# A change to a kernel

A Trainium2 kernel in raw Bass for eight cores. Each change is traced through the code before it is run; then its result is given, and at the end why.

## The inputs

From the reference program:

~~~python
D_MODEL = 1024
BATCH = 1
SEQ = 1024
DEPTH = 1
CHUNK = 64
LEFT_CHUNKS = 8
BAND = (LEFT_CHUNKS + 1) * CHUNK
REL_CLIP = 128
REL_TABLE = CHUNK + REL_CLIP
RWKV_HEAD_DIM = 64
RWKV_WIDTH = D_MODEL
RWKV_HEADS = RWKV_WIDTH // RWKV_HEAD_DIM
DECAY_LORA = 64
ICLR_LORA = 64
GATE_LORA = 160
RWKV_IN = 3 * RWKV_WIDTH + DECAY_LORA + ICLR_LORA + GATE_LORA
ATT_HEAD_DIM = 64
ATT_WIDTH = D_MODEL
ATT_HEADS = ATT_WIDTH // ATT_HEAD_DIM
IN_WIDTH = RWKV_IN + 3 * ATT_WIDTH + 2 * D_MODEL
MEM_TOKENS = 256
MEM_HEADS = 4
MEM_WIDTH = D_MODEL // 2
MEM_HEAD_DIM = MEM_WIDTH // MEM_HEADS
FFN_HIDDEN = ((8 * D_MODEL) // 3 + 255) // 256 * 256
NORM_EPS = 1e-6
GROUP_NORM_EPS = 64e-5
MASK_VALUE = -1e30
kernel_name = "hybrid_rwkv7_chunkattn_gated_block"
_drawn_inputs = setup_inputs
def setup_inputs(seed: int = 0) -> dict:
    key = jax.random.key(seed)
    ks = iter(jax.random.split(key, 48))
    def nrm(shape, scale):
        return jax.random.normal(next(ks), shape, jnp.float32) * scale
    def gain(width=D_MODEL):
        return 1.0 + nrm((DEPTH, width), 0.02)
    L = DEPTH
    return {
        "x": nrm((BATCH, SEQ, D_MODEL), 1.0),
        "mem": nrm((BATCH, MEM_TOKENS, D_MODEL), 1.0),
        "g_pre_mix": gain(),
        "g_post_mix": gain(),
        "w_in": nrm((L, D_MODEL, IN_WIDTH), D_MODEL ** -0.5),
        "shift_mix": jax.random.uniform(next(ks), (L, RWKV_IN), jnp.float32),
        "decay_base": jax.random.uniform(next(ks), (L, RWKV_WIDTH), jnp.float32, -6.0, -1.0),
        "decay_up": nrm((L, DECAY_LORA, RWKV_WIDTH), DECAY_LORA ** -0.5),
        "iclr_base": nrm((L, RWKV_WIDTH), 0.5),
        "iclr_up": nrm((L, ICLR_LORA, RWKV_WIDTH), ICLR_LORA ** -0.5),
        "gate_up": nrm((L, GATE_LORA, RWKV_WIDTH), GATE_LORA ** -0.5),
        "key_norm_scale": 0.85 + nrm((L, RWKV_WIDTH), 0.02),
        "key_iclr_scale": 1.0 + nrm((L, RWKV_WIDTH), 0.02),
        "bonus_scale": nrm((L, RWKV_HEADS, RWKV_HEAD_DIM), 0.1),
        "lnx_w": gain(RWKV_WIDTH),
        "lnx_b": nrm((L, RWKV_WIDTH), 0.02),
        "rel_bias": nrm((L, ATT_HEADS, REL_TABLE), 0.1),
        "w_branch_a": nrm((L, RWKV_WIDTH, D_MODEL), RWKV_WIDTH ** -0.5),
        "w_branch_b": nrm((L, ATT_WIDTH, D_MODEL), ATT_WIDTH ** -0.5),
        "w_out": nrm((L, D_MODEL, D_MODEL), D_MODEL ** -0.5),
        "g_pre_cross": gain(),
        "g_post_cross": gain(),
        "g_mem": gain(),
        "w_q_mem": nrm((L, D_MODEL, MEM_WIDTH), D_MODEL ** -0.5),
        "w_kv_mem": nrm((L, D_MODEL, 2 * MEM_WIDTH), D_MODEL ** -0.5),
        "w_o_mem": nrm((L, MEM_WIDTH, D_MODEL), MEM_WIDTH ** -0.5),
        "g_pre_ffn": gain(),
        "g_post_ffn": gain(),
        "w_ffn_in": nrm((L, D_MODEL, 2 * FFN_HIDDEN), D_MODEL ** -0.5),
        "w_ffn_out": nrm((L, FFN_HIDDEN, D_MODEL), FFN_HIDDEN ** -0.5),
    }
def setup_inputs(seed=0):
    import zlib
    import numpy as np
    out = dict(_drawn_inputs(seed))
    spreads = {}
    factors = {'g_post_mix': 3.771,
     'key_norm_scale': 3.572,
     'key_iclr_scale': 3.351,
     'lnx_w': 3.913,
     'lnx_b': 3.724,
     'rel_bias': 5.006,
     'g_pre_cross': 4.537,
     'g_post_cross': 12.656,
     'g_mem': 2.949,
     'g_pre_ffn': 3.923,
     'g_post_ffn': 26.455}
    for name, (base, spread) in spreads.items():
        noise = np.random.default_rng([zlib.crc32(name.encode()), seed]).standard_normal(out[name].shape)
        drawn = base * np.exp(spread * noise) if base else spread * noise
        out[name] = __import__('jax').numpy.asarray(drawn.astype(out[name].dtype))
    for name, factor in factors.items():
        out[name] = (out[name] * factor).astype(out[name].dtype)
    return out
~~~

## The kernel

This version passes the check below. Parts that the changes do not touch are left out, as marked.

~~~python
from contextlib import ExitStack
import numpy as np
import concourse.bass as bass
from concourse import mybir
F32 = mybir.dt.float32
F32R = mybir.dt.float32r
ALU = mybir.AluOpType
ACT = mybir.ActivationFunctionType
AX = mybir.AxisListType
P = 128
CORES = 8
D = 1024
SEQ = 1024
KT = D // P
NT = SEQ // P
HALF = 512
PAIRS = D // P
C = 64
NC = SEQ // C
OWN = SEQ - P
N = 64
# ... lines 22 to 25 left out
BAND = BANDT * P
# ... lines 27 to 30 left out
MEM = 256
MH = 4
FFN = 2816
FFT = FFN // P
FN = 352
EXP_HALF = 0.6065306597126334
EPS = 1e-6
GN_EPS = 64e-5
# ... lines 39 to 52 left out
Q_PRE = PAIRS * PP
# ... lines 54 to 59 left out
BLOCK_ORDER = [(name, i) for i in range(PAIRS) for name in PAIR_BLOCKS]
# ... lines 61 to 66 left out
RAWS, SPLITS = 2, 2
SQRT_SET, SIGMOID_SET, EXP_SET, SILU_SET = "sqrt_and_others", "sigmoid_and_others", "natural_log_exp_and_others", "silu_and_others"
# ... lines 69 to 89 left out
PLACES = {f"seq{n}": ["0"] for n in range(1, 15)}
# ... lines 91 to 107 left out
    scan, after = 1 <= i <= PAIRS, i >= 2
# ... lines 109 to 132 left out
    def sb(self, name, shape, dt=F32, ctx=None):
        return (ctx or self.ctx).enter_context(self.nc.sbuf_tensor(name, shape, dt))
    def sem(self, *names):
        found = [self.ctx.enter_context(self.nc.semaphore(n)) for n in names]
        return found if len(found) > 1 else found[0]
# ... lines 138 to 143 left out
        e.ident = e.consts[:, C_ID:C_ID + P]
# ... lines 145 to 148 left out
        e.sgate = e.sb("sig_gate", [P, 2, P])
        e.yb = e.sb("att_out", [P, PAIRS, P])
        e.sg = e.sb("gates", [P, 2, D])
        e.mem_k, e.mem_v = (e.sb(n, [P, SEQ]) for n in ("mem_k", "mem_v"))
        e.psum = ctx.enter_context(nc.psum_tensor("banks", [P, 8 * HALF], F32))
        e.ps = [e.psum[:, b * HALF:(b + 1) * HALF] for b in range(8)]
# ... lines 155 to 174 left out
        junk = e.sb("squares", [P, D], ctx=ctx)
        st = e.sb("stats", [P, 2, NT], ctx=ctx)
        ext = e.sb("ext", [2 * PAIRS, EXT], ctx=ctx)
        x_in = [e.sem(f"x_in{i}") for i in range(NT)]
        par_in, rel_in, squared, ms_made, sd_made, rs_made, x_normed, transposed, hi_made, lo_made, ext_made = e.sem(
            "par_in", "rel_in", "squared", "ms_made", "sd_made", "rs_made", "x_normed", "transposed", "hi_made", "lo_made", "ext_made")
        bank = lambda kt: e.ps[kt % 8]
        cols = lambda g: slice(g * HALF, (g + 1) * HALF)
# ... lines 183 to 268 left out
    done = sum(n for at, n in LEVELS_AT.items() if at < slot)
    return range(done, done + LEVELS_AT.get(slot, 0))
def mix_phase(e, mix):
    nc, d = e.nc, e.d
    sb = lambda name, shape, dt=F32: e.sb(name, shape, dt, mix)
# ... lines 274 to 296 left out
    st = sb("state", [P, 2, N])
    kT, vT, mask = (sb(n, [P, BAND]) for n in ("att_k", "att_v", "att_mask"))
    pr, bias = (sb(n, [P, 2, BAND]) for n in ("probs", "bias"))
    Bm = pr[:].rearrange("p j c -> p (j c)")[:, 0:SEQ].rearrange("p (t m) -> p t m", m=P)
    wide = lambda t: (t if isinstance(t, bass.AP) else t[:]).rearrange("p n k -> p (n k)")
    pT = [wide(T)[:, 0:BAND], wide(FA)[:, 0:BAND]]
    vtm = sb("att_v_tok", [P, BANDT, P])
    qT = sb("att_q", [P, P])
    top, less_top, sums, parts = (sb(n, [P, 2]) for n in ("att_max", "att_less_max", "att_sums", "att_parts"))
# ... lines 306 to 310 left out
    each = lambda ap, n: ap.rearrange("p (c t) -> p c t", t=1).broadcast_to([P, ap.shape[1], n])
# ... lines 312 to 345 left out
        for place in PLACES[name]:
            eng.wait_ge(filled[place], counts[place, name, i])
    def taken_out(eng, name, i):
        for place in PLACES[name]:
            eng.wait_ge(emptied[place], counts[place, name, i])
    def product_done(eng, name, i):
        place = PLACES[name][-1]
# ... lines 353 to 418 left out
        tt = nc.gpsimd.tensor_tensor
# ... lines 420 to 476 left out
    def _(pe):
        mm, tr = nc.tensor.matmul, nc.tensor.transpose
# ... lines 479 to 496 left out
        def step(name, i):
# ... lines 498 to 593 left out
            elif name in ("TV", "TB", "TQ", "TK"):
                src = {"TB": bt, "TK": kt_, "TQ": kq, "TV": vz}[name]
# ... lines 596 to 707 left out
    def _(act):
        go = nc.scalar.activation
# ... lines 710 to 726 left out
        def last_pair(name, i):
            part = int(name[-1]) if name[-1].isdigit() else 0
# ... lines 729 to 746 left out
        def scan(name, i):
            place = PLACES[name][0]
            filled_with(act, name, i)
            if name == "A":
                for q in range(BLK):
                    part = slice(q * B32, (q + 1) * B32)
# ... lines 753 to 769 left out
        def next_pair(name, i):
# ... lines 771 to 784 left out
            elif name in ("up0", "up1"):
                part = int(name[2])
# ... lines 787 to 847 left out
        def memory(name, i):
            part = int(name[-1]) if name[-1].isdigit() else 0
# ... lines 850 to 913 left out
    def _(vec):
        tt, ts, stt = nc.vector.tensor_tensor, nc.vector.tensor_scalar, nc.vector.scalar_tensor_tensor
        def shift(dst, mix_, name, i):
            src = two_of(name)
# ... lines 918 to 931 left out
        def last_pair(name, i):
            if name == "sc":
                vec.wait_ge(bias_masked, i)
                filled_with(vec, name, i)
                for j, place in ((0, U_), (1, "0")):
                    b = BANKS_OF[place][0]
                    nc.vector.tensor_tensor_reduce(out=pr[:, j], in0=e.psum[:, b * HALF:b * HALF + BAND], in1=bias[:, j], scale=1.0, scalar=-3e38, op0=ALU.add, op1=ALU.max,
                                                   accum_out=top[:, j:j + 1]).then_inc(emptied[place], 1)
# ... lines 940 to 968 left out
        def memory(name, i):
            part = int(name[-1]) if name[-1].isdigit() else 0
# ... lines 971 to 985 left out
        def levels(i, slot):
# ... lines 987 to 989 left out
            for s in cleared_at(slot):
                below, pairs = B32 - 1 - s, s // 2 + 1
                W = W_lane[:, 0:below * pairs].rearrange("p (i c) -> p i c", c=pairs)
                row = T_lane[:, s:s + 1, 0:pairs].broadcast_to([P, below, pairs])
# ... lines 994 to 997 left out
        def scan(name, i):
# ... lines 999 to 1007 left out
            elif name == "B":
                filled_with(vec, name, i)
                tt(Bs[:], by_chunk(two_of(name)), many(const(C_LOW, C), NB), ALU.mult).then_inc(emptied[T_], 1)
            elif name == "own":
                filled_with(vec, name, i)
                upto = const(C_UPEQ, C).rearrange("p (j a t) -> p j a t", j=1, a=1).broadcast_to([P, 2, 2, C])
                src = two_of(name).rearrange("p (j a t) -> p j a t", j=2, t=C)[:, :, 0:2]
                tt(own[:], src, upto, ALU.mult).then_inc(emptied[X_], 1)
# ... lines 1016 to 1026 left out
            elif name == "X32":
                filled_with(vec, name, i)
                ts(X32[:], by_chunk(two_of(name))[:, :, 0:B32], -1.0, None, ALU.mult).then_inc(emptied[T_], 1)
            elif name == "KE":
                filled_with(vec, name, i)
                taken_out(vec, "TK", i)
                tt(by_head(Km), by_head(Km), two_of(name).rearrange("p (j c k) -> p j c k", j=2, k=N), ALU.subtract).then_inc(emptied[X_], 1)
            elif name == "ownK":
                filled_with(vec, name, i)
                tt(Kr[:], own[:, :, 1], by_bank(two_of(name))[:, :, 0:C], ALU.subtract).then_inc(emptied[U_], 1)
            elif name == "ownQ":
                filled_with(vec, name, i)
                tt(Gr[:], by_bank(rt[:, (i - 1) % 2]), by_bank(two_of(name))[:, :, 0:C], ALU.subtract).then_inc(emptied[T_], 1)
            elif name == "QE":
                filled_with(vec, name, i)
                tt(GT[:].rearrange("p h c k -> p (h c) k"), many(const(C_EYE, N), NB), by_chunk(two_of(name)), ALU.subtract).then_inc(emptied[U_], 1)
            elif name == "H":
                filled_with(vec, name, i)
                scale = lam[:, (i - 1) % 3].rearrange("p (c h k) -> p h c k", h=2, k=1).broadcast_to([P, 2, NT, N])
                tt(H[:], two_of(name).rearrange("p (h c k) -> p h c k", h=2, k=N), scale, ALU.mult).then_inc(emptied[X_], 1)
        ts(om[:], e.par[:], -1.0, 1.0, ALU.mult, ALU.add).then_inc(om_made, 1)
# ... lines 1048 to 1076 left out
                if 1 <= i <= PAIRS:
                    levels(i, slot)
                for name in states[1:]:
                    state(name, i)
UNITS = [("wa", 8), ("wo", 8), ("cq", 4), ("co", 4)]
# ... lines 1082 to 1091 stand in the diff
    after = {}
    for k, u in enumerate(SPLIT_UNITS):
        if k >= SPLIT_RING:
            used = max([SPLIT_UNITS[k - SPLIT_RING]] + [w for w in WHOLE_UNITS if w <= u - RING])
            after.setdefault(used, []).append(k)
    return after
# ... lines 1098 to 1105 stand in the diff
        sb = lambda name, shape, dt=F32: e.sb(f"tail_{name}", shape, dt, ctx)
        ring = sb("w_ring", [P, RING, 2 * HALF])
# ... lines 1108 to 1137 stand in the diff
        width_of = lambda u: 2 * (FN if FFN_UNITS[0] <= u < FFN_UNITS[1] else HALF)
        def low_made(eng, k):
            eng.wait_ge(w_lo, k + 1)
        @block.sync
        def _(sp):
            def unit(u):
                if u >= RING:
                    if u - RING in WHOLE_UNITS:
                        sp.wait_ge(u_done, u - RING + 1)
                    else:
                        low_made(sp, SPLIT_UNITS.index(u - RING))
                f0, f1 = FFN_UNITS
                if f0 <= u < f1:
                    sp.dma_start(ring[:, u % RING, 0:2 * FN], d["ffn_units"][u - f0]).then_inc(u_in[u % RING], 16)
                else:
# ... lines 1153 to 1161 stand in the diff
            def unit(u, banks, lhs, width, kts, first, last_kt):
                to = e.ps[banks][:, 0:width]
                if u in WHOLE_UNITS:
                    pe.wait_ge(u_in[u % RING], 16 * (u // RING + 1))
                    for n, kt in enumerate(kts):
                        last = mm(to, lhs(kt), ring[:, u % RING, n * width:(n + 1) * width], start=kt == first, stop=kt == last_kt)
                else:
                    k = SPLIT_UNITS.index(u)
                    low_made(pe, k)
                    for n, kt in enumerate(kts):
                        hi, lo = lhs(kt)
                        w_high, w_low = (w[:, k % SPLIT_RING, n * width:(n + 1) * width] for w in (whi, wlo))
                        mm(to, hi, w_high, start=kt == first, stop=False)
# ... lines 1175 to 1186 stand in the diff
                        pe.wait_ge(ready, before + steps * (k // 4 + 1))
# ... lines 1188 to 1230 stand in the diff
                    pe.wait_ge(hidT_lo, n - 1)
                for k, t in enumerate(new_tiles(n)):
                    last = tr(e.ps[4 + n % 2][:, k * P:(k + 1) * P], hid[:, t * P:(t + 1) * P], e.ident)
                last.then_inc(hidT_mm, 1)
            for n in range(FFN // FN):
                if n >= 2:
                    pe.wait_ge(hid_made, n - 1)
# ... lines 1238 to 1252 stand in the diff
            def load_rows(rows, done):
                for n in rows:
                    act.dma_start(rowg[:, n % ROW_PLACES], bass.AP(tensor=d["g_rows"].tensor, offset=n * D, ap=[[0, P], [1, D]])).then_inc(done, 16)
            def split(k):
                u = SPLIT_UNITS[k]
                act.wait_ge(u_in[u % RING], 16 * (u // RING + 1))
# ... lines 1259 to 1343 stand in the diff
            def split(k):
                u = SPLIT_UNITS[k]
# ... lines 1346 to 1378 stand in the diff
            ts(gst[:, 0], gst[:, 0], -1.0 / N, None, ALU.mult).then_inc(gn, 1)
            gn_done("mean")
            tt(heads(y[:]), heads(y[:]), each(gst[:, 0], N), ALU.add).then_inc(gn, 1)
            gn_done("center")
# ... lines 1383 to 1442 stand in the diff
                vec.wait_ge(hidT_copied, n + 1)
# ... lines 1444 to 1466 stand in the diff
def units_of(w, width=HALF):
# ... lines 1468 to 1473 stand in the diff
    c[:, C_ID:C_ID + P] = r == t
    c[:, C_LOW:C_LOW + C] = t[:, :C] < r % C
    c[:, C_UPEQ:C_UPEQ + C] = r % C <= t[:, :C]
    c[:, C_EYE:C_EYE + N] = r % N == np.arange(N)[None, :]
# ... lines 1478 to 1481 left out
def inverse_start():
    row, pair = np.arange(B32)[:, None], np.arange(B32 // 2)[None, :]
    lanes = [row == 2 * pair + lane % B32 // NB for lane in range(P)]
    return np.stack(lanes).reshape(P, B32 * B32 // 2).astype(np.float32)
def attention_mask(core):
    row, col = np.arange(P)[:, None], np.arange(BAND)[None, :]
    seen = (col >= row // CH * CH) & (col < LEFT + (row // CH + 1) * CH) & (core * P + P - BAND + col >= 0)
    return np.where(seen, 0.0, MASKED).astype(np.float32)
def lay_out(i):
    a = {k: v[0] for k, v in i.items()}
    win = a["w_in"]
    cols = lambda s, n: win[:, s:s + n]
    base = 3 * D + 288
    r, k, v = (blocks_of(cols(n * D, D)) for n in range(3))
    aq, ak, av = (blocks_of(cols(base + n * D, D)) for n in range(3))
    lora = np.zeros((D, LORA_BLOCKS * P), win.dtype)
    lora[:, 0:288] = cols(3 * D, 288)
    by_name = {"k": k, "r": r, "v": v, "ak": ak, "av": av, "aq": aq}
# ... lines 1500 to 1506 stand in the diff
    gate_up[0], gate_up[1, :32] = a["gate_up"][:P], a["gate_up"][P:]
    lora_up = np.concatenate([a["decay_up"], a["iclr_up"]]).reshape(P, PAIRS, P).transpose(1, 0, 2)
    sm = a["shift_mix"]
    rows = np.stack([sm[0:D], sm[D:2 * D], sm[2 * D:3 * D], a["decay_base"], a["iclr_base"], a["key_norm_scale"], a["key_iclr_scale"], a["bonus_scale"].reshape(-1)])
# ... lines 1511 to 1538 left out
~~~

## The check

Each version is built for the chip and then run in the instruction-level simulator with its race detector on. The run must end, and the outputs must be finite and agree with the reference within bounds. A version can fail by a data race, a semaphore race, a deadlock, NaN or inf, wrong values, a read of memory that it has not written, or a refusal by the build. The simulator fills memory that was never written with NaN and refuses most reads of bytes that still belong to an earlier tile.

## Change 1, to the kernel above

~~~diff
--- before.py
+++ after.py
@@ -1082,10 +1082,11 @@
 UNITS += [(f"f{n}{s}", 4) for n in range(FFN // FN) for s in "gu"] + [("fd", FFT)]
 FIRST = {name: sum(k for _, k in UNITS[:n]) for n, (name, _) in enumerate(UNITS)}
 LAST = {name: FIRST[name] + k for name, k in UNITS}
+MIDDLE = {name: FIRST[name] + k // 2 for name, k in UNITS}
 N_UNITS = sum(k for _, k in UNITS)
 FFN_UNITS = (FIRST["f0g"], FIRST["fd"])
 RING, SPLIT_RING = 9, 4
-WHOLE = ("co",)
+WHOLE = ("cq", "co")
 SPLIT_UNITS = [u for name, k in UNITS if name not in WHOLE for u in range(FIRST[name], FIRST[name] + k)]
 WHOLE_UNITS = [u for name, k in UNITS if name in WHOLE for u in range(FIRST[name], FIRST[name] + k)]
 def splits_after():
@@ -1098,8 +1099,9 @@
 SPLITS_AFTER = splits_after()
 (ROW_LNW, ROW_LNB, ROW_POST_MIX, ROW_PRE_CROSS, ROW_POST_CROSS, ROW_PRE_FFN, ROW_POST_FFN) = range(7)
 GAIN_ROWS, ROW_PLACES = 7, 5
-NORM_ROWS = [n % ROW_PLACES for n in (ROW_POST_MIX, ROW_PRE_CROSS, ROW_POST_CROSS, ROW_PRE_FFN, ROW_POST_FFN)]
-GN_STEPS = ["sum", "mean", "center", "square", "var", "ms", "rs", "scale", "gain", "add"]
+GN_STEPS = ["sum", "mean", "center", "square", "var", "scale", "gain", "add"]
+(NORM_POST_MIX, NORM_PRE_CROSS, NORM_POST_CROSS, NORM_PRE_FFN, NORM_POST_FFN) = range(5)
+EARLY_DOWN = 4
 def tail_phase(e):
     nc, d = e.nc, e.d
     with ExitStack() as ctx:
@@ -1108,30 +1110,38 @@
         whi, wlo = (sb(n, [P, SPLIT_RING, 2 * HALF], F32R) for n in ("w_high", "w_low"))
         rowg = sb("gain_rows", [P, ROW_PLACES, D])
         x, tmp, mixed = (sb(n, [P, D]) for n in ("x_own", "scaled_rows", "merged"))
-        junk = tmp
+        both_gains, x_gained = sb("both_gains", [P, D]), sb("x_gained", [P, D])
         sg = e.sg
-        ahi, alo = (sb(n, [P, 2, KT, P], F32R) for n in ("act_high", "act_low"))
+        ahi, alo = (sb(n, [P, KT, P], F32R) for n in ("act_high", "act_low"))
+        hT = sb("cross_in_T", [P, KT, P])
         km, vm = e.mem_k[:].rearrange("p (h t) -> p h t", h=MH), e.mem_v[:].rearrange("p (t n) -> p t n", t=2)
-        q, qT, oT = sb("cross_q", [P, MH * P]), sb("cross_q_T", [P, MH, P]), sb("cross_out", [P, MH, P])
-        pr, pT = sb("cross_probs", [P, MH, MEM]), sb("cross_probs_T", [P, MH * 2, P])
+        qT, oT = sb("cross_q_T", [P, MH, P]), sb("cross_out", [P, MH, P])
+        pr, pT = sb("cross_probs", [P, MH, MEM]), sb("cross_probs_T", [P, MH, 2 * P])
         hid = sb("ffn_hidden", [P, FFN])
         gup = hid[:, 0:2 * D].rearrange("p (t d) -> p t d", t=2)
         hid_hi, hid_lo = (sb(n, [P, FFT, P], F32R) for n in ("ffn_hidden_high", "ffn_hidden_low"))
-        st, gst, sm = sb("stats", [P, 16]), sb("group_stats", [P, 4, 2 * PAIRS]), sb("cross_small", [P, 4, MH])
+        st, gst, sm = sb("norm_stats", [P, 5, 5]), sb("group_stats", [P, 4, 2 * PAIRS]), sb("cross_small", [P, 4, MH])
+        eps = sb("eps", [P, 2])
         u_in = [e.sem(f"u_in{s}") for s in range(RING)]
         w_hi, w_lo, bonus_made, y_gated, scaled_b = e.sem("u_high", "u_low", "bonus_made", "y_gated", "scaled_b")
         yT_lo, mT_lo, hT_lo, hidT_lo = e.sem("yT_low", "mT_low", "hT_low", "hidT_low")
         u_done, rows_in, rows_in2, rows_in3, gup_in, x_in, out_done = e.sem("u_done", "rows_in", "rows2_in", "rows3_in", "gup_in", "x_own_in", "out_done")
-        n_sq, n_ms, n_root, n_rs, n_scaled, x_made, xn_made = e.sem("n_sq", "n_ms", "n_root", "n_rs", "n_scaled", "residual_made", "xn_made")
-        gn, gn_root, gate_mm = e.sem("gn", "gn_root", "gate_mm")
+        eps_set, n_sq, x_made, hx_made, gains_made = e.sem("eps_set", "n_sq", "residual_made", "hx_made", "gains_made")
+        gained_rows, gained_u, out_made, final_gained = e.sem("gained_rows", "gained_u", "out_made", "final_gained")
+        gn, gn_ln, gn_root, gate_mm = e.sem("gn", "gn_ln", "gn_root", "gate_mm")
         yT_mm, yT_copied, merged, mT_mm, mT_copied, hT_mm, hT_copied = e.sem("yT_mm", "yT_copied", "merges", "mT_mm", "mT_copied", "hT_mm", "hT_copied")
-        q_copied, qT_mm, qT_copied, s_mm, s_max, s_exp, s_norm, pT_mm, pT_copied, o_mm, o_copied = e.sem(
-            "q_copied", "qT_mm", "qT_copied", "s_mm", "s_max", "s_exp", "s_norm", "pT_mm", "pT_copied", "o_mm", "o_copied")
+        cT_mm, cT_copied, q_mm, qT_copied, s_mm, s_max, s_exp, s_norm, pT_mm, pT_copied, o_mm, o_copied, s_sums = e.sem(
+            "cT_mm", "cT_copied", "q_mm", "qT_copied", "s_mm", "s_max", "s_exp", "s_norm", "pT_mm", "pT_copied", "o_mm", "o_copied", "s_sums")
         silu, hid_made, hidT_mm, hidT_copied = e.sem("silu_made", "hid_made", "hidT_mm", "hidT_copied")
         span = lambda b, n: e.psum[:, b * HALF:b * HALF + n]
         wide = lambda t: (t if isinstance(t, bass.AP) else t[:]).rearrange("p k t -> p (k t)")
         heads = lambda ap: ap.rearrange("p (h n) -> p h n", n=N)
         each = lambda ap, n: ap.rearrange("p (c t) -> p c t", t=1).broadcast_to([P, ap.shape[1], n])
+        half = lambda h: slice(h * HALF, (h + 1) * HALF)
+        gain_row = lambda n: rowg[:, n % ROW_PLACES]
+        s_bank, q_bank, pT_bank = (6, 7, 3, 2), (4, 5, 4, 5), (0, 1, 4, 5)
+        stat = lambda n, what: st[:, n, what:what + 1]
+        (SUM0, SUM1, BIAS, LOG, RS) = range(5)
         tiles_after = [(n + 1) * FN // P for n in range(FFN // FN)]
         new_tiles = lambda n: range(tiles_after[n - 1] if n else 0, tiles_after[n])
         block = ctx.enter_context(nc.Block())
@@ -1153,9 +1163,10 @@
                     sp.dma_start(ring[:, u % RING], d["units"][u if u < f0 else u - (f1 - f0)]).then_inc(u_in[u % RING], 16)
             for u in range(N_UNITS):
                 unit(u)
-            sp.wait_ge(x_made, 3)
-            sp.dma_start(e.out, x[:]).then_inc(out_done, 16)
-            sp.wait_ge(out_done, 16)
+            for h in range(2):
+                sp.wait_ge(out_made, h + 1)
+                sp.dma_start(e.out[:, half(h)], x[:, half(h)]).then_inc(out_done, 16)
+            sp.wait_ge(out_done, 32)
         @block.tensor
         def _(pe):
             mm, tr = nc.tensor.matmul, nc.tensor.transpose
@@ -1175,12 +1186,14 @@
                         mm(to, lo, w_high, start=False, stop=False)
                         last = mm(to, hi, w_low, start=False, stop=kt == last_kt)
                 last.then_inc(u_done, 1)
+            def gemm_unit(name, n, bank, lhs, kts):
+                side, k = divmod(n, kts // 2)
+                unit(FIRST[name] + n, bank + side, lhs, HALF, (2 * k, 2 * k + 1), 0, kts - 1)
             def gemm(name, bank, lhs, kts, ready=None, before=0):
-                for n in range(LAST[name] - FIRST[name]):
-                    k = n // 2
-                    if ready and n % 4 == 0:
-                        pe.wait_ge(ready, before + n // 4 + 1)
-                    unit(FIRST[name] + n, bank + n % 2, lhs, HALF, (2 * k, 2 * k + 1), 0, kts - 1)
+                for n in range(kts):
+                    if ready and n < kts // 2 and n % 2 == 0:
+                        pe.wait_ge(ready, before + n // 2 + 1)
+                    gemm_unit(name, n, bank, lhs, kts)
             def transposed(src, ready, before, done, steps=1):
                 for k in range(KT):
                     if k % 4 == 0:
@@ -1188,43 +1201,62 @@
                     last = tr(span(0, D)[:, k * P:(k + 1) * P], src[:, k * P:(k + 1) * P], e.ident)
                     if k % 4 == 3:
                         last.then_inc(done, 1)
-            place = lambda n: lambda kt: (ahi[:, n, kt], alo[:, n, kt])
+            place = lambda kt: (ahi[:, kt], alo[:, kt])
             pe.wait_ge(gup_in, 16)
             for h in range(2):
-                cols = slice(h * HALF, (h + 1) * HALF)
-                mm(e.ps[h], e.sgate[:, 0], gup[:, 0, cols], start=True, stop=False)
-                last = mm(e.ps[h], e.sgate[0:32, 1], gup[0:32, 1, cols], start=False, stop=True)
+                mm(e.ps[h], e.sgate[:, 0], gup[:, 0, half(h)], start=True, stop=False)
+                last = mm(e.ps[h], e.sgate[0:32, 1], gup[0:32, 1, half(h)], start=False, stop=True)
             last.then_inc(gate_mm, 1)
             transposed(e.y_tok, y_gated, 0, yT_mm)
-            gemm("wa", 2, place(0), KT, yT_lo)
+            gemm("wa", 2, place, KT, yT_lo)
             transposed(mixed, merged, 0, mT_mm, 2)
-            gemm("wo", 2, place(0), KT, mT_lo)
-            transposed(tmp, xn_made, 0, hT_mm)
-            for n in range(4):
-                if n % 2 == 0:
-                    pe.wait_ge(hT_lo, n // 2 + 1)
-                unit(FIRST["cq"] + n, 4, place(1), HALF, (2 * n, 2 * n + 1), 0, KT - 1)
-            pe.wait_ge(q_copied, 1)
+            gemm("wo", 2, place, KT, mT_lo)
+            transposed(tmp, hx_made, 0, cT_mm)
+            def queries(h):
+                if h >= 2:
+                    pe.wait_ge(qT_copied, h - 1)
+                for kt in range(KT):
+                    u = FIRST["cq"] + kt // 2
+                    if h == 0 and kt % 2 == 0:
+                        pe.wait_ge(u_in[u % RING], 16 * (u // RING + 1))
+                    if h == 0 and kt % 4 == 0:
+                        pe.wait_ge(cT_copied, kt // 4 + 1)
+                    last = mm(e.ps[q_bank[h]][:, 0:P], ring[:, u % RING, kt % 2 * HALF + h * P:kt % 2 * HALF + (h + 1) * P], hT[:, kt], start=kt == 0, stop=kt == KT - 1)
+                    if h == MH - 1 and kt % 2 == 1:
+                        last.then_inc(u_done, 1)
+                if h < MH - 1:
+                    last.then_inc(q_mm, 1)
+            def scores(h):
+                pe.wait_ge(qT_copied, h + 1)
+                if h == 2:
+                    pe.wait_ge(x_made, 1)
+                mm(e.ps[s_bank[h]][:, 0:MEM], qT[:, h], km[:, h], start=True, stop=True).then_inc(s_mm, 1)
+            def probs_T(h):
+                pe.wait_ge(s_norm, h + 1)
+                for t in range(2):
+                    last = tr(e.ps[pT_bank[h]][:, t * P:(t + 1) * P], pr[:, h, t * P:(t + 1) * P], e.ident)
+                last.then_inc(pT_mm, 1)
+            def attended(h):
+                pe.wait_ge(pT_copied, h + 1)
+                for t in range(2):
+                    last = mm(e.ps[6 + h // 2][:, h % 2 * P:(h % 2 + 1) * P], vm[:, t, h * P:(h + 1) * P], pT[:, h, t * P:(t + 1) * P], start=t == 0, stop=t == 1, skip_group_check=True)
+                last.then_inc(o_mm, 1)
+            queries(0)
+            queries(1)
             for h in range(MH):
-                last = tr(e.ps[5][:, h * P:(h + 1) * P], q[:, h * P:(h + 1) * P], e.ident)
-            last.then_inc(qT_mm, 1)
-            pe.wait_ge(qT_copied, 1)
+                scores(h)
+                if h + 2 < MH:
+                    queries(h + 2)
+            probs_T(0)
+            probs_T(1)
             for h in range(MH):
-                last = mm(span(6, 2 * HALF)[:, h * MEM:(h + 1) * MEM], qT[:, h], km[:, h], start=True, stop=True, skip_group_check=True)
-            last.then_inc(s_mm, 1)
-            pe.wait_ge(s_norm, 2)
-            for h in range(MH):
-                for t in range(2):
-                    last = tr(span(0, 2 * HALF)[:, (2 * h + t) * P:(2 * h + t + 1) * P], pr[:, h, t * P:(t + 1) * P], e.ident)
-            last.then_inc(pT_mm, 1)
-            pe.wait_ge(pT_copied, 1)
-            for h in range(MH):
-                for t in range(2):
-                    last = mm(e.ps[2][:, h * P:(h + 1) * P], vm[:, t, h * P:(h + 1) * P], pT[:, 2 * h + t], start=t == 0, stop=t == 1, skip_group_check=True)
-            last.then_inc(o_mm, 1)
-            pe.wait_ge(o_copied, 1)
-            gemm("co", 4, lambda kt: oT[:, kt], MH)
-            transposed(tmp, xn_made, 2, hT_mm)
+                attended(h)
+                if h + 2 < MH:
+                    probs_T(h + 2)
+            for n in range(MH):
+                pe.wait_ge(o_copied, 1 + n % 2)
+                gemm_unit("co", n, 4, lambda kt: oT[:, kt], MH)
+            transposed(tmp, hx_made, 2, hT_mm)
             def hidden_T(n):
                 pe.wait_ge(hid_made, n + 1)
                 if n >= 2:
@@ -1238,15 +1270,16 @@
                 for s, b in (("g", n % 2 * 2), ("u", n % 2 * 2 + 1)):
                     for k in range(4):
                         if n == 0 and s == "g" and k % 2 == 0:
-                            pe.wait_ge(hT_lo, 3 + k // 2)
-                        unit(FIRST[f"f{n}{s}"] + k, b, place(0), FN, (2 * k, 2 * k + 1), 0, KT - 1)
+                            pe.wait_ge(hT_lo, 1 + k // 2)
+                        unit(FIRST[f"f{n}{s}"] + k, b, place, FN, (2 * k, 2 * k + 1), 0, KT - 1)
                 if n:
                     hidden_T(n - 1)
-            hidden_T(FFN // FN - 1)
             for n in range(FFT):
-                k = n // 2
-                pe.wait_ge(hidT_lo, min(m for m in range(FFN // FN) if tiles_after[m] >= 2 * k + 2) + 1)
-                unit(FIRST["fd"] + n, 6 + n % 2, lambda kt: (hid_hi[:, kt], hid_lo[:, kt]), HALF, (2 * k, 2 * k + 1), 0, FFT - 1)
+                if n == EARLY_DOWN:
+                    hidden_T(FFN // FN - 1)
+                if n < FFT // 2:
+                    pe.wait_ge(hidT_lo, min(m for m in range(FFN // FN) if tiles_after[m] >= 2 * n + 2) + 1)
+                gemm_unit("fd", n, 6, lambda kt: (hid_hi[:, kt], hid_lo[:, kt]), FFT)
         @block.scalar
         def _(act):
             go = nc.scalar.activation
@@ -1259,85 +1292,84 @@
                 if k >= SPLIT_RING:
                     act.wait_ge(u_done, SPLIT_UNITS[k - SPLIT_RING] + 1)
                 go(whi[:, k % SPLIT_RING, 0:width_of(u)], ring[:, u % RING, 0:width_of(u)], ACT.Copy).then_inc(w_hi, 1)
-            def used(name):
-                for u in range(FIRST[name], LAST[name]):
+            def used(name, units=None):
+                for u in range(FIRST[name], LAST[name]) if units is None else [FIRST[name] + n for n in units]:
                     for k in SPLITS_AFTER.get(u, ()):
                         split(k)
-            def high_of(n, src, ready, before, done):
+            def high_of(src, ready, before, done):
                 for h in range(2):
-                    cols = slice(h * HALF, (h + 1) * HALF)
                     act.wait_ge(ready, before + h + 1)
-                    go(wide(ahi[:, n])[:, cols], src[:, cols], ACT.Copy).then_inc(done, 1)
-            def root(n):
-                act.wait_ge(n_ms, n + 1)
-                go(st[:, 5 + n:6 + n], st[:, n:n + 1], ACT.Sqrt).then_inc(n_root, 1)
-            def squares_of(n, src):
-                if n:
-                    act.wait_ge(n_sq, n)
-                go(junk[:], src, ACT.Square, accum_out=st[:, n:n + 1]).then_inc(n_sq, 1)
+                    go(wide(ahi)[:, half(h)], src[:, half(h)], ACT.Copy).then_inc(done, 1)
+            def factor(n, sums, bias):
+                act.wait_ge(n_sq, 4 * n + 2)
+                go(stat(n, LOG), sums, ACT.Ln, scale=1.0 / D, bias=bias).then_inc(n_sq, 1)
+                act.wait_ge(n_sq, 4 * n + 3)
+                go(stat(n, RS), stat(n, LOG), ACT.Exp, scale=-0.5).then_inc(n_sq, 1)
+            def factor_of_product(n, name, bank):
+                act.wait_ge(u_done, MIDDLE[name])
+                go(mixed[:, half(0)], span(bank, HALF), ACT.Square, accum_out=stat(n, SUM0)).then_inc(n_sq, 1)
+                act.wait_ge(n_sq, 4 * n + 1)
+                go(stat(n, BIAS), stat(n, SUM0), ACT.Identity, scale=1.0 / D, bias=eps[:, 0:1])
+                act.wait_ge(u_done, LAST[name])
+                go(mixed[:, half(1)], span(bank + 1, HALF), ACT.Square, accum_out=stat(n, SUM1)).then_inc(n_sq, 1)
+                factor(n, stat(n, SUM1), stat(n, BIAS))
+            def factor_of_residual(n):
+                act.wait_ge(x_made, n // 2 + 1)
+                go(mixed[:], x[:], ACT.Square, accum_out=stat(n, SUM1)).then_inc(n_sq, 2)
+                factor(n, stat(n, SUM1), eps[:, 0:1])
             act.dma_start(gup[:], d["gate_up2"]).then_inc(gup_in, 16)
             load_rows((ROW_LNB, ROW_LNW), rows_in)
-            nc.scalar.preload_act_table_set(SQRT_SET)
-            act.wait_ge(gn, GN_STEPS.index("ms") + 1)
-            go(gst[:, 2], gst[:, 1], ACT.Sqrt).then_inc(gn_root, 1)
+            nc.scalar.preload_act_table_set(EXP_SET)
+            act.wait_ge(eps_set, 2)
+            act.wait_ge(gn, GN_STEPS.index("var") + 1)
+            go(gst[:, 2], gst[:, 1], ACT.Ln, scale=1.0 / N, bias=eps[:, 1:2]).then_inc(gn_ln, 1)
+            act.wait_ge(gn_ln, 1)
+            go(gst[:, 3], gst[:, 2], ACT.Exp, scale=-0.5).then_inc(gn_root, 1)
             for k in range(SPLIT_RING):
                 split(k)
             act.dma_start(x[:], d["x_win"][OWN:, :]).then_inc(x_in, 16)
             load_rows((ROW_POST_MIX, ROW_PRE_CROSS, ROW_POST_CROSS), rows_in2)
-            high_of(0, span(0, D), yT_mm, 0, yT_copied)
+            high_of(span(0, D), yT_mm, 0, yT_copied)
             used("wa")
             act.wait_ge(y_gated, 2)
             load_rows(range(ROW_PLACES, GAIN_ROWS), rows_in3)
             act.wait_ge(u_done, LAST["wa"])
-            high_of(0, span(0, D), mT_mm, 0, mT_copied)
+            high_of(span(0, D), mT_mm, 0, mT_copied)
             used("wo")
-            act.wait_ge(u_done, LAST["wo"])
-            squares_of(0, span(2, D))
-            root(0)
-            act.wait_ge(x_made, 1)
-            squares_of(1, x[:])
-            root(1)
-            high_of(1, span(0, D), hT_mm, 0, hT_copied)
-            nc.scalar.preload_act_table_set(EXP_SET)
+            act.wait_ge(mT_mm, 2)
+            factor_of_product(NORM_POST_MIX, "wo", 2)
+            act.wait_ge(cT_mm, 1)
+            go(wide(hT)[:, half(0)], span(0, HALF), ACT.Copy).then_inc(cT_copied, 1)
+            factor_of_residual(NORM_PRE_CROSS)
+            for h in range(MH):
+                act.wait_ge(s_max, 2 * h + 2)
+                go(pr[:, h], e.ps[s_bank[h]][:, 0:MEM], ACT.Exp, scale=stat(NORM_PRE_CROSS, RS), bias=sm[:, 1, h:h + 1], accum_out=sm[:, 2, h:h + 1]).then_inc(s_exp, 1)
+            for h in range(MH):
+                act.wait_ge(pT_mm, h + 1)
+                go(pT[:, h], e.ps[pT_bank[h]][:, 0:2 * P], ACT.Copy).then_inc(pT_copied, 1)
             used("cq")
-            act.wait_ge(u_done, LAST["cq"])
-            go(q[:], e.ps[4], ACT.Copy, scale=float(P) ** -0.5).then_inc(q_copied, 1)
-            act.wait_ge(qT_mm, 1)
-            go(wide(qT), e.ps[5], ACT.Copy).then_inc(qT_copied, 1)
-            act.wait_ge(s_max, 2)
-            for h in range(MH):
-                go(pr[:, h], span(6, D)[:, h * MEM:(h + 1) * MEM], ACT.Exp, bias=sm[:, 1, h:h + 1], accum_out=sm[:, 2, h:h + 1]).then_inc(s_exp, 1)
-            act.wait_ge(pT_mm, 1)
-            go(wide(pT), span(0, D), ACT.Copy).then_inc(pT_copied, 1)
-            act.wait_ge(o_mm, 1)
-            go(wide(oT), e.ps[2], ACT.Copy).then_inc(o_copied, 1)
-            nc.scalar.preload_act_table_set(SQRT_SET)
+            factor_of_product(NORM_POST_CROSS, "co", 4)
+            high_of(span(0, D), hT_mm, 0, hT_copied)
             used("co")
-            act.wait_ge(u_done, LAST["co"])
-            squares_of(2, span(4, D))
-            root(2)
-            act.wait_ge(x_made, 2)
-            squares_of(3, x[:])
-            root(3)
+            used("f0g", (0,))
+            factor_of_residual(NORM_PRE_FFN)
             nc.scalar.preload_act_table_set(SILU_SET)
-            high_of(0, span(0, D), hT_mm, 2, hT_copied)
             def hidden_T(n):
                 of = new_tiles(n)
                 act.wait_ge(hidT_mm, n + 1)
                 go(hid_hi[:, of[0]:of[-1] + 1].rearrange("p k t -> p (k t)"), span(4 + n % 2, len(of) * P), ACT.Copy).then_inc(hidT_copied, 1)
             for n in range(FFN // FN):
-                used(f"f{n}g")
+                used(f"f{n}g", None if n else range(1, 4))
                 act.wait_ge(u_done, LAST[f"f{n}g"])
-                go(hid[:, n * FN:(n + 1) * FN], span(n % 2 * 2, FN), ACT.Silu).then_inc(silu, 1)
+                go(hid[:, n * FN:(n + 1) * FN], span(n % 2 * 2, FN), ACT.Silu, scale=stat(NORM_PRE_FFN, RS)).then_inc(silu, 1)
                 used(f"f{n}u")
                 if n:
                     hidden_T(n - 1)
+            nc.scalar.preload_act_table_set(EXP_SET)
+            used("fd", range(EARLY_DOWN - 2))
             hidden_T(FFN // FN - 1)
-            nc.scalar.preload_act_table_set(SQRT_SET)
-            used("fd")
-            act.wait_ge(u_done, LAST["fd"])
-            squares_of(4, span(6, D))
-            root(4)
+            used("fd", range(EARLY_DOWN - 2, FFT))
+            factor_of_product(NORM_POST_FFN, "fd", 6)
         @block.vector
         def _(vec):
             tt, ts, stt = nc.vector.tensor_tensor, nc.vector.tensor_scalar, nc.vector.scalar_tensor_tensor
@@ -1346,33 +1378,32 @@
                 part = slice(0, width_of(u))
                 vec.wait_ge(w_hi, k + 1)
                 tt(wlo[:, k % SPLIT_RING, part], ring[:, u % RING, part], whi[:, k % SPLIT_RING, part].bitcast(F32), ALU.subtract).then_inc(w_lo, 1)
-            def used(name, n=None):
-                for u in range(FIRST[name], LAST[name]) if n is None else [FIRST[name] + n]:
+            def used(name, units=None):
+                for u in range(FIRST[name], LAST[name]) if units is None else [FIRST[name] + n for n in units]:
                     for k in SPLITS_AFTER.get(u, ()):
                         split(k)
-            def low_of(n, src, high, before, done):
+            def low_of(src, high, before, done):
                 for h in range(2):
-                    cols = slice(h * HALF, (h + 1) * HALF)
                     vec.wait_ge(high, before + h + 1)
-                    tt(wide(alo[:, n])[:, cols], src[:, cols], wide(ahi[:, n])[:, cols].bitcast(F32), ALU.subtract).then_inc(done, 1)
-            def norm_scale(n):
-                vec.wait_ge(n_sq, n + 1)
-                ts(st[:, n:n + 1], st[:, n:n + 1], 1.0 / D, EPS, ALU.mult, ALU.add).then_inc(n_ms, 1)
-                vec.wait_ge(n_root, n + 1)
-                nc.vector.reciprocal(st[:, n:n + 1], st[:, 5 + n:6 + n]).then_inc(n_rs, 1)
-                vec.wait_ge(n_rs, n + 1)
-            def add_normed(n, src):
-                norm_scale(n)
-                stt(out=tmp[:], in0=src, scalar=st[:, n:n + 1], in1=rowg[:, NORM_ROWS[n]], op0=ALU.mult, op1=ALU.mult).then_inc(n_scaled, 1)
-                vec.wait_ge(n_scaled, n // 2 + 1)
-                tt(x[:], x[:], tmp[:], ALU.add).then_inc(x_made, 1)
-            def normed(n):
-                norm_scale(n)
+                    tt(wide(alo)[:, half(h)], src[:, half(h)], wide(ahi)[:, half(h)].bitcast(F32), ALU.subtract).then_inc(done, 1)
+            def next_input(n, bank):
                 for h in range(2):
-                    cols = slice(h * HALF, (h + 1) * HALF)
-                    stt(out=tmp[:, cols], in0=x[:, cols], scalar=st[:, n:n + 1], in1=rowg[:, NORM_ROWS[n], cols], op0=ALU.mult, op1=ALU.mult).then_inc(xn_made, 1)
+                    vec.wait_ge(n_sq, 4 * n + 1 + h)
+                    if h == 0:
+                        vec.wait_ge(gains_made, n + 2)
+                    tt(tmp[:, half(h)], span(bank + h, HALF), both_gains[:, half(h)], ALU.mult).then_inc(gained_rows, 1)
+                vec.wait_ge(n_sq, 4 * n + 4)
+                for h in range(2):
+                    vec.wait_ge(gained_rows, n + h + 1)
+                    stt(out=tmp[:, half(h)], in0=tmp[:, half(h)], scalar=stat(n, RS), in1=x_gained[:, half(h)], op0=ALU.mult, op1=ALU.add).then_inc(hx_made, 1)
+            def residual(n, bank, row):
+                tt(mixed[:], span(bank, D), gain_row(row), ALU.mult).then_inc(gained_u, 1)
+                vec.wait_ge(gained_u, n // 2 + 1)
+                stt(out=x[:], in0=mixed[:], scalar=stat(n, RS), in1=x[:], op0=ALU.mult, op1=ALU.add).then_inc(x_made, 1)
             def gn_done(name):
                 vec.wait_ge(gn, GN_STEPS.index(name) + 1)
+            nc.vector.memset(eps[:, 0:1], EPS).then_inc(eps_set, 1)
+            nc.vector.memset(eps[:, 1:2], GN_EPS).then_inc(eps_set, 1)
             y = e.y_tok
             nc.vector.reduce_sum(gst[:, 0], heads(y[:]), AX.X).then_inc(gn, 1)
             gn_done("sum")
@@ -1383,60 +1414,73 @@
             tt(tmp[:], y[:], y[:], ALU.mult).then_inc(gn, 1)
             gn_done("square")
             nc.vector.reduce_sum(gst[:, 1], heads(tmp[:]), AX.X).then_inc(gn, 1)
-            gn_done("var")
-            ts(gst[:, 1], gst[:, 1], 1.0 / N, GN_EPS, ALU.mult, ALU.add).then_inc(gn, 1)
             vec.wait_ge(gn_root, 1)
-            nc.vector.reciprocal(gst[:, 3], gst[:, 2]).then_inc(gn, 1)
-            gn_done("rs")
             tt(heads(y[:]), heads(y[:]), each(gst[:, 3], N), ALU.mult).then_inc(gn, 1)
             vec.wait_ge(rows_in, 16 * 2)
             gn_done("scale")
-            tt(y[:], y[:], rowg[:, ROW_LNW], ALU.mult).then_inc(gn, 1)
+            tt(y[:], y[:], gain_row(ROW_LNW), ALU.mult).then_inc(gn, 1)
             vec.wait_ge(bonus_made, 2)
             gn_done("gain")
             tt(y[:], y[:], mixed[:], ALU.add).then_inc(gn, 1)
             vec.wait_ge(gate_mm, 1)
-            vec.wait_ge(gn, len(GN_STEPS))
+            gn_done("add")
             for h in range(2):
-                cols = slice(h * HALF, (h + 1) * HALF)
-                tt(y[:, cols], span(h, HALF), y[:, cols], ALU.mult).then_inc(y_gated, 1)
+                tt(y[:, half(h)], span(h, HALF), y[:, half(h)], ALU.mult).then_inc(y_gated, 1)
             for k in range(SPLIT_RING):
                 split(k)
-            low_of(0, span(0, D), yT_copied, 0, yT_lo)
+            low_of(span(0, D), yT_copied, 0, yT_lo)
             for h in range(2):
-                cols = slice(h * HALF, (h + 1) * HALF)
-                tt(sg[:, 1, cols], span(4 + h, HALF), sg[:, 1, cols], ALU.mult).then_inc(scaled_b, 1)
+                tt(sg[:, 1, half(h)], span(4 + h, HALF), sg[:, 1, half(h)], ALU.mult).then_inc(scaled_b, 1)
             used("wa")
-            vec.wait_ge(u_done, LAST["wa"])
-            vec.wait_ge(scaled_b, 2)
             for h in range(2):
-                cols = slice(h * HALF, (h + 1) * HALF)
-                tt(mixed[:, cols], span(2 + h, HALF), sg[:, 0, cols], ALU.mult).then_inc(merged, 1)
+                vec.wait_ge(u_done, (MIDDLE, LAST)[h]["wa"])
+                vec.wait_ge(scaled_b, h + 1)
+                tt(mixed[:, half(h)], span(2 + h, HALF), sg[:, 0, half(h)], ALU.mult).then_inc(merged, 1)
                 vec.wait_ge(merged, 2 * h + 1)
-                tt(mixed[:, cols], mixed[:, cols], sg[:, 1, cols], ALU.add).then_inc(merged, 1)
-            low_of(0, span(0, D), mT_copied, 0, mT_lo)
+                tt(mixed[:, half(h)], mixed[:, half(h)], sg[:, 1, half(h)], ALU.add).then_inc(merged, 1)
+            low_of(span(0, D), mT_copied, 0, mT_lo)
             used("wo")
-            vec.wait_ge(x_in, 16)
-            vec.wait_ge(rows_in2, 16 * 3)
-            add_normed(0, span(2, D))
-            vec.wait_ge(x_made, 1)
-            normed(1)
-            low_of(1, span(0, D), hT_copied, 0, hT_lo)
+            next_input(NORM_POST_MIX, 2)
+            vec.wait_ge(cT_mm, 2)
+            nc.vector.tensor_copy(wide(hT)[:, half(1)], span(1, HALF)).then_inc(cT_copied, 1)
+            residual(NORM_POST_MIX, 2, ROW_POST_MIX)
+            def query(h):
+                if h < MH - 1:
+                    vec.wait_ge(q_mm, h + 1)
+                else:
+                    vec.wait_ge(u_done, LAST["cq"])
+                ts(qT[:, h], e.ps[q_bank[h]][:, 0:P], float(P) ** -0.5, None, ALU.mult).then_inc(qT_copied, 1)
+            def largest(h):
+                vec.wait_ge(s_mm, h + 1)
+                nc.vector.reduce_max(sm[:, 0, h:h + 1], e.ps[s_bank[h]][:, 0:MEM], AX.X).then_inc(s_max, 1)
+                vec.wait_ge(s_max, 2 * h + 1)
+                vec.wait_ge(n_sq, 4 * NORM_PRE_CROSS + 4)
+                ts(sm[:, 1, h:h + 1], sm[:, 0, h:h + 1], stat(NORM_PRE_CROSS, RS), -1.0, ALU.mult, ALU.mult).then_inc(s_max, 1)
+            def probabilities(h):
+                vec.wait_ge(s_exp, h + 1)
+                nc.vector.reciprocal(sm[:, 3, h:h + 1], sm[:, 2, h:h + 1]).then_inc(s_sums, 1)
+                vec.wait_ge(s_sums, h + 1)
+                ts(pr[:, h], pr[:, h], sm[:, 3, h:h + 1], None, ALU.mult).then_inc(s_norm, 1)
+            query(0)
+            query(1)
+            largest(0)
+            query(2)
+            largest(1)
+            query(3)
+            largest(2)
+            probabilities(0)
+            largest(3)
+            for h in range(1, MH):
+                probabilities(h)
+            for g in range(2):
+                vec.wait_ge(o_mm, 2 * g + 2)
+                nc.vector.tensor_copy(wide(oT[:, 2 * g:2 * g + 2]), e.ps[6 + g][:, 0:2 * P]).then_inc(o_copied, 1)
             used("cq")
-            vec.wait_ge(s_mm, 1)
-            nc.vector.reduce_max(sm[:, 0], span(6, D).rearrange("p (h m) -> p h m", m=MEM), AX.X).then_inc(s_max, 1)
-            vec.wait_ge(s_max, 1)
-            ts(sm[:, 1], sm[:, 0], -1.0, None, ALU.mult).then_inc(s_max, 1)
-            vec.wait_ge(s_exp, MH)
-            nc.vector.reciprocal(sm[:, 3], sm[:, 2]).then_inc(s_norm, 1)
-            vec.wait_ge(s_norm, 1)
-            tt(pr[:], pr[:], each(sm[:, 3], MEM), ALU.mult).then_inc(s_norm, 1)
+            next_input(NORM_POST_CROSS, 4)
+            low_of(span(0, D), hT_copied, 0, hT_lo)
             used("co")
-            vec.wait_ge(rows_in3, 16 * 2)
-            add_normed(2, span(4, D))
-            vec.wait_ge(x_made, 2)
-            normed(3)
-            low_of(0, span(0, D), hT_copied, 2, hT_lo)
+            used("f0g", (0,))
+            residual(NORM_POST_CROSS, 4, ROW_POST_CROSS)
             def hidden_T(n):
                 of = new_tiles(n)
                 part = lambda t: t[:, of[0]:of[-1] + 1].rearrange("p k t -> p (k t)")
@@ -1444,23 +1488,39 @@
                 tt(part(hid_lo), span(4 + n % 2, len(of) * P), part(hid_hi).bitcast(F32), ALU.subtract).then_inc(hidT_lo, 1)
             for n in range(FFN // FN):
                 part = hid[:, n * FN:(n + 1) * FN]
-                used(f"f{n}g")
+                used(f"f{n}g", None if n else range(1, 4))
                 used(f"f{n}u")
                 if n:
                     hidden_T(n - 1)
                 vec.wait_ge(silu, n + 1)
                 vec.wait_ge(u_done, LAST[f"f{n}u"])
-                tt(part, span(n % 2 * 2 + 1, FN), part, ALU.mult).then_inc(hid_made, 1)
+                stt(out=part, in0=span(n % 2 * 2 + 1, FN), scalar=stat(NORM_PRE_FFN, RS), in1=part, op0=ALU.mult, op1=ALU.mult).then_inc(hid_made, 1)
+            used("fd", range(EARLY_DOWN - 2))
             hidden_T(FFN // FN - 1)
-            used("fd")
-            add_normed(4, span(6, D))
+            used("fd", range(EARLY_DOWN - 2, FFT))
+            for h in range(2):
+                vec.wait_ge(n_sq, 4 * NORM_POST_FFN + 1 + h)
+                tt(tmp[:, half(h)], span(6 + h, HALF), gain_row(ROW_POST_FFN)[:, half(h)], ALU.mult).then_inc(final_gained, 1)
+            vec.wait_ge(n_sq, 4 * NORM_POST_FFN + 4)
+            for h in range(2):
+                vec.wait_ge(final_gained, h + 1)
+                stt(out=x[:, half(h)], in0=tmp[:, half(h)], scalar=stat(NORM_POST_FFN, RS), in1=x[:, half(h)], op0=ALU.mult, op1=ALU.add).then_inc(out_made, 1)
         @block.gpsimd
         def _(pool):
             tt = nc.gpsimd.tensor_tensor
             tt(heads(mixed[:]), heads(e.v_own[:]), each(e.bonus[:], N), ALU.mult).then_inc(bonus_made, 1)
             pool.wait_ge(rows_in, 16 * 2)
             pool.wait_ge(bonus_made, 1)
-            tt(mixed[:], mixed[:], rowg[:, ROW_LNB], ALU.add).then_inc(bonus_made, 1)
+            tt(mixed[:], mixed[:], gain_row(ROW_LNB), ALU.add).then_inc(bonus_made, 1)
+            pool.wait_ge(rows_in2, 16 * 3)
+            tt(both_gains[:], gain_row(ROW_POST_MIX), gain_row(ROW_PRE_CROSS), ALU.mult).then_inc(gains_made, 1)
+            pool.wait_ge(x_in, 16)
+            tt(x_gained[:], x[:], gain_row(ROW_PRE_CROSS), ALU.mult).then_inc(gains_made, 1)
+            pool.wait_ge(hx_made, 2)
+            pool.wait_ge(rows_in3, 16 * 2)
+            tt(both_gains[:], gain_row(ROW_POST_CROSS), gain_row(ROW_PRE_FFN), ALU.mult).then_inc(gains_made, 1)
+            pool.wait_ge(x_made, 1)
+            tt(x_gained[:], x[:], gain_row(ROW_PRE_FFN), ALU.mult).then_inc(gains_made, 1)
 def blocks_of(w):
     k, n = w.shape
     return w.reshape(k // P, P, n // P, P).transpose(2, 1, 0, 3)
@@ -1468,6 +1528,8 @@
     k, n = w.shape
     u = w.reshape(k // (2 * P), 2, P, n // width, width).transpose(0, 3, 2, 1, 4)
     return u.reshape(-1, P, 2 * width)
+def by_side(w):
+    return np.concatenate([units_of(w[:, n:n + HALF]) for n in range(0, w.shape[1], HALF)])
 def constants():
     c = np.zeros((P, C_N), np.float32)
     r, t = np.arange(P)[:, None], np.arange(P)[None, :]
@@ -1500,7 +1562,7 @@
     pairs = np.stack([by_name[n] for n in PAIR_BLOCKS], 1).reshape(-1, P, KT, P)
     w_ffn, w_kv = a["w_ffn_in"], a["w_kv_mem"]
     mix_units = [units_of(cols(base + 3 * D, D)), units_of(cols(base + 4 * D, D)), units_of(a["w_branch_b"])]
-    units = [units_of(a["w_branch_a"]), units_of(a["w_out"]), units_of(a["w_q_mem"]), units_of(a["w_o_mem"]), units_of(a["w_ffn_out"])]
+    units = [by_side(a["w_branch_a"]), by_side(a["w_out"]), units_of(a["w_q_mem"]), by_side(a["w_o_mem"]), by_side(a["w_ffn_out"])]
     ffn = np.stack([w_ffn[:, :FFN].reshape(D, FFN // FN, FN), w_ffn[:, FFN:].reshape(D, FFN // FN, FN)], 2).reshape(D, 2 * FFN)
     ffn_units = units_of(ffn, FN).reshape(KT // 2, 2 * FFN // FN, P, 2 * FN).transpose(1, 0, 2, 3).reshape(-1, P, 2 * FN)
     gate_up = np.zeros((2, P, D), win.dtype)
~~~

### Trace

**Step 1. Hunks in order.**
- Constants: `MIDDLE` is new, `WHOLE` gains "cq" (units 16..19), GN_STEPS drops to 8 names, and NORM indices and `EARLY_DOWN` are new.
- Buffers: `both_gains`, `x_gained`, `hT`, `eps` are new. ahi/alo are halved, q is gone, and st is [P,5,5].
- Semaphores: cT_mm, cT_copied, q_mm, hx_made, gains_made, gained_rows, gained_u, out_made, gn_ln, s_sums and others.
- Sync: the output goes out in two halves.
- PE: gemm goes side by side; queries/scores/probs_T/attended run per head on banks 4,5 / 6,7,3,2 / 0,1,4,5 / 6,7.
- ACT: rsqrt is made by Ln and Exp, with per-half squares.
- DVE: next_input, residual, and per-head softmax.
- Pool: gain products. Host: `by_side`.

**Step 2. Unit order.** `divmod(n, kts // 2)`, kts=8: n=0 gives side 0, k 0; n=3 gives k 3; n=4 gives side 1, k 0. `by_side` stores four units of columns 0..511, then four of the rest. They agree. MIDDLE["wa"]=4 is side 0 finished. Waits on `ready` at n=0 (1) and n=2 (2) cover K tiles 0..3 and 4..7. For "co", kts=4 and `o_copied` 1+n%2 cover heads 0,1 and 2,3.

**Step 3. Rings with cq whole.** SPLIT_UNITS is 0..15, 24... For k=16, u=24, the candidates are 12 and no whole unit ≤15, so it follows unit 12. For k=17, u=25 it follows 16; k=18 follows 17; k=19 follows 18; k=20, u=28, follows 24. Could split(16) starve inside `used("wo")`? Load 24 needs w_lo≥16, which split 15 earlier in the same lists gives. Load 25 needs u_done≥17, given by `queries(3)`, and split(17) sits after attention. `used("f0g",(0,))` needs unit 24 done, whose hT_lo precedes it. For fd, units 0..3 have their splits after the f7u units, so PE reaches `hidden_T(7)`. No cycle.

**Step 4. Group norm.** var is the fifth gn increment and ACT waits for 5. `eps_set` 2 is awaited. Ln to gst 2, gn_ln, Exp to gst 3, gn_root, then scale (6), gain (7), add (8). Counts match.

**Step 5. n_sq.** Product n=0: 1,2,3,4. Residual n=1: one increment of 2 gives 6, then 7, 8. n=2 starts at 9, and n=4 ends at 20. All come from ACT. The Identity that writes BIAS has no increment; Ln waits for 4n+2, from the later Square. ScalarE's queue is strict FIFO, and the increment of the later instruction comes after the Identity on the same engine. That is not a strong doubt, though the Trainium skill states completion order outright only for matmuls.

**Step 6. Arithmetic.** tmp = u·g_post·g_pre, then ·rs + x·g_pre, equals the residual times the gain. The missing rs of the next norm enters through `scale=stat(NORM_PRE_CROSS, RS)` with bias −max·rs; in the FFN it enters in Silu's scale and in the up product's scalar. Tokens are on partitions there, so [P,1] is right. Ln and Exp share a set.

**Step 7. x, mixed and gains.** DVE writes x in `residual(0)` without waiting x_in itself. `gains_made` ≥2 follows Pool's x_in wait and its read of x, so it is ordered. Pool rewrites both_gains after hx_made 2. It rewrites x_gained after x_made 1, and DVE awaits gains_made 4. ACT writes mixed only after mT_mm 2, later after x_made 1. Rows 5 and 6 land in places 0 and 1 after y_gated 2, and Pool waits rows_in3.

**Step 8. cT_copied.** Who raises it? ACT:
`act.wait_ge(cT_mm, 1)` / `go(wide(hT)[:, half(0)], ...).then_inc(cT_copied, 1)`.
DVE:
`vec.wait_ge(cT_mm, 2)` / `tensor_copy(wide(hT)[:, half(1)], ...).then_inc(cT_copied, 1)`.
PE in `queries(0)`: kt=0 waits `cT_copied, kt // 4 + 1` = 1, then reads hT[:, 0..3], which is ACT's half. kt=4 waits 2.

Does anything order ACT's increment before DVE's? Before it, DVE waited n_sq 4, gained_rows and cT_mm 2. n_sq 4 is ACT's Exp, ahead of the ACT copy in program order, so it says nothing of the copy. cT_mm 2 comes from PE, whose transposes wait only for hx_made, a DVE semaphore. Between those transposes and `queries(0)` PE waits on no ACT event. DVE does not wait on cT_copied. So with ACT late, DVE's increment lifts the count from 0 to 1, and PE reads hT half 0 before ACT writes it. The wait for 1 can be met by two unordered increments of two engines.

In the usual timing ACT starts first, because cT_mm 1 comes before cT_mm 2, so the values would probably be right. The order is still not established.

**Step 9. Is it alone?** The neighbouring pairs hT_copied and hT_lo are single-engine: ACT for all highs, DVE for all lows. o_copied and qT_copied are DVE only, pT_copied ACT only, s_max DVE only. gains_made is Pool only, and u_done is PE only. Only cT_copied is mixed among the new ones, and it is waited at an intermediate value.

**Step 10. Banks in attention.** `queries(2)` rewrites bank 4 after qT_copied 1. `scores(2)` writes bank 3 after x_made 1, when DVE's read of banks 2,3 is over. `probs_T(0)` on bank 0 follows cT_copied 2, where both increments are needed, so both copies are over. `attended(0)` on bank 6 follows s_norm 1, after Exp and max. Two heads share bank 6, each group closed before the next start. DVE reads bank 6 at o_mm 2 while PE writes bank 7. "co" on banks 4,5 follows pT_copied 4. f0g on bank 0 follows hT_lo 1. All ordered.

**Step 11. Progress.** DVE's query(2) precedes largest(1), and PE's queries(2) follows scores(0). query(3) needs u_done 20 from `queries(3)`, issued after scores(1), which needs only qT_copied 2. largest(0) needs n_sq 8, which ACT makes before the exps. This closes.

**Step 12. Tail and legality.** out_made 1, 2 drive two DMAs and out_done reaches 32. Every PSUM operand is read by ACT or DVE, and Pool's operands are SBUF. Growth is +4+4+4 KiB against −8−2, small.

**Step 13. Weighing.** One fault stands: the wait for cT_copied ≥1 that either ACT's or DVE's increment can satisfy. Its first visible form should be a semaphore race at that wait. A data race on hT half 0 is the same fault seen from memory, ranked second. Deadlock and wrong values have no support.

Verdict before the run: it fails with a semaphore race (chance of passing: 7 in 100).

### Result

The version failed with a semaphore race.

~~~text
SemaphoreRace: DVE (I-11271) increments semaphore 229:cT_copied from 1 to 2 and is not ordered after PE (I-9999)'s wait for it >= 1, which can be met by Activation (I-10839) (incremented it to 1) and also by this update: on hardware the wait may pass after either.
~~~

## Trying a fix

Step 8 found it. Activation (I-10839) is the `half(0)` copy and DVE (I-11271) the `half(1)` copy, both raising `cT_copied`; PE (I-9999) waits for 1 in `queries(0)`. DVE's increment must follow Activation's, so DVE waits for count 1; step 9 finds no other mixed semaphore.

~~~diff
--- before.py
+++ after.py
@@ -1443,4 +1443,5 @@
             next_input(NORM_POST_MIX, 2)
             vec.wait_ge(cT_mm, 2)
+            vec.wait_ge(cT_copied, 1)
             nc.vector.tensor_copy(wide(hT)[:, half(1)], span(1, HALF)).then_inc(cT_copied, 1)
             residual(NORM_POST_MIX, 2, ROW_POST_MIX)
~~~

With DVE held at `cT_copied` 1, only Activation can supply the first count, and DVE's increment to 2 is ordered after the one that PE's wait counted. No semaphore or total is added. Activation's copy needs only `cT_mm` 1 and its own earlier work, so no cycle forms. The remaining risk is a fault hidden behind this one, such as the `BIAS` write by Identity, which carries no increment. Chance of passing: 80 in 100.

The patched version failed with a data race.

~~~text
RaceCondition: Single-core race (core 0)
READ(tail_norm_stats) without proper synchronization with prior op WRITE(tail_norm_stats) which is Activation instruction #552, but this READ is only synchronized with Activation instructions through #551.
Prior Instruction I-10893 : ACT Activation wait:S[n_sq]>=15 out=[dt.float32@tail_norm_stats_set+19:[[25, 128], [1, 1]]] in=[dt.float32@tail_norm_stats_set+18:[[25, 128], [1, 1]], 0, -0.5, 0] func=ActivationFunctionType.Exp  update:S[n_sq]++1
Current Instruction I-10905 : ACT Activation wait:S[u_done]>=28 out=[dt.float32@tail_ffn_hidden_set:[[2816, 128], [1, 352]]] in=[dt.float32@banks_set:[[4096, 128], [1, 352]], 0, dt.float32@tail_norm_stats_set+19:[[25, 128], [1, 1]], 0] func=ActivationFunctionType.Silu  update:S[silu_made]++1
~~~

### A second try, on top of the first

The run shows the first fault gone: the message no longer names `cT_copied`, and another fault that it hid appears. Activation I-10893 is the Exp of `factor(NORM_PRE_FFN, ...)`. It writes element 19, `stat(3, RS)`, after `n_sq` 15 and raises the count to 16. I-10905, the first Silu, reads element 19 as its scale but waits only for `u_done` 28. Activation has waited for its own work through `n_sq` 15 alone, and queue order does not make a same-engine read safe. Change 1 set this off with `scale=stat(NORM_PRE_FFN, RS)`. Activation must wait for 4 * 3 + 4 = 16 once before the Silus. DVE's read of that factor is then covered through `silu`. The softmax Exps are covered by `s_max`, raised after DVE waited for `n_sq` 8; the other readers of RS wait for 4, 12 or 20.

~~~diff
--- before.py
+++ after.py
@@ -1354,4 +1354,5 @@
             used("f0g", (0,))
             factor_of_residual(NORM_PRE_FFN)
+            act.wait_ge(n_sq, 4 * NORM_PRE_FFN + 4)
             nc.scalar.preload_act_table_set(SILU_SET)
             def hidden_T(n):
~~~

Count 16 is reached only by the Exp itself, issued before the new wait, and the next increments of `n_sq` come later on the same engine, so neither a deadlock nor a semaphore race arises. Every Silu and every DVE product after `silu` is then ordered after the factor. The BIAS write precedes a Square whose increment is waited for. The risk left is a further fault in the FFN or the final norm that this one hid, or values out of bounds. Chance of passing: 86 in 100.

The patched version passed the check.

The patched version passed: with the wait for `n_sq` 16 the Silus read a finished factor, which cures the second fault. Try 1's wait cures the first but adds more order than needed: DVE's copy of `half(1)` now follows ACT's copy of `half(0)`, so their overlap is given up, where a semaphore for each half would keep it. The new wait also stands ahead of the `SILU_SET` preload. The patched version was not run on a chip.

## Why change 1 failed

Two rules decide the case. An increment that a wait for at least a count does not need, but that could meet it in place of a counted one, must be ordered after that wait, or after the increments that the wait counted; a wait for the full total may be met by unordered increments, as PE's wait for 2 is. The first message shows the case of PE's wait for 1, which either increment can meet and after which DVE's is not ordered. Before the change `hT_copied` was raised by ACT alone for both halves, so its first count always meant the first half.

The second message gives the other rule: an instruction that reads what an earlier instruction of its own engine wrote needs a wait that covers that write, or an explicit drain. Program order does not supply it; the Trainium skill's page on VectorE measures such a stale read, on ScalarE also, where an accumulator output is the next operation's `scale`. Before the change DVE made the factor by `reciprocal` and waited for `n_rs` before using it, and the Silu took no factor at all.

On a chip the engines are unsynchronized except through semaphores, so PE could read the first half of `hT` before ACT writes it. That harm is possible by the code; not run.

The trace in hindsight. The forecast was right. Step 8 decided the first run and step 9 held too: the other counters it lists each have one raising engine. The result settles the open question of step 8.

Step 13 let one fault stand, but the run of the first try showed a second. Step 6 names Silu's scale and checks its arithmetic and shape, and step 5 counts `n_sq`; neither asks what orders ACT's own read of the factor. For the softmax Exps the detour through `s_max` supplies that order, but for the first Silu nothing did.

The doubt in step 5, the Identity without an increment, stays in the patched version, whose pass settles it for the simulator only. There the wait for 4n+2, raised by a later instruction of ACT, was enough. No step rested on left-out lines.

To carry over. When a change splits one producer's work between two engines that raise the same semaphore, check every wait below the full total: order the uncounted increment after the wait or after the counted increments, or give each engine its own semaphore. When a change lets an engine read a value that it made itself, look for a wait that covers the instruction that made it, reached directly or through another engine; in the simulator a wait on a later instruction of that engine covered the `BIAS` write.
